# A change to a kernel

A Trainium2 kernel in raw Bass. Each change is traced through the code before it is run; then its result is given, and at the end why.

## The inputs

From the reference program:

~~~python
D_MODEL = 1024
BATCH = 1
SEQ = 256
DEPTH = 2
GRID_W = 64
CTX_LEN = 256
D_MIX = D_MODEL
HEAD_DIM = 64
ATT_W = D_MIX // 2
N_HEADS = ATT_W // HEAD_DIM
N_KV_HEADS = 2
GQA_GROUP = N_HEADS // N_KV_HEADS
KV_W = N_KV_HEADS * HEAD_DIM
CONV_W = D_MIX // 4
FOUR_W = D_MIX - ATT_W - CONV_W
FOUR_HEADS = 4
FOUR_HEAD_DIM = FOUR_W // FOUR_HEADS
CONV_K = 31
WINDOW = 128
BLOCK = 128
ROPE_BASE = 10000.0
EPS = 1e-6
NEG_INF = -1e30
SPLITS = (ATT_W, KV_W, KV_W, ATT_W, CONV_W, CONV_W, CONV_W, FOUR_W, FOUR_W)
IN_W = ATT_W + 2 * KV_W + ATT_W + 3 * CONV_W + 2 * FOUR_W
DEPTH_2 = 1
ROPE_THETA = 10000.0
RMS_EPS = 1e-6
Q_BLOCK = 128
A_HEADS = 8
A_KV_HEADS = 2
IDX_HEADS = 4
IDX_DIM = 64
TOPK_MAX = 256
B_PATTERNS = ((128, 1), (512, 4), (2048, 16))
B_N_GROUPS = 3
B_HEADS = 8
MEM_LEN = 256
M_HEADS = 4
M_HEAD_DIM = 128
BRANCH_WIDTH = 512
N_BRANCHES = 3
MOE_GROUPS = 4
EXPERTS_PER_GROUP = 4
N_EXPERTS = 16
MOE_TOPK = 2
EXPERT_HIDDEN = 512
IN_WIDTH = 6212
def setup_inputs(seed=0):
    out = dict(first_inputs(seed))
    for name, value in second_inputs(seed + 1).items():
        if name != "x":
            out[name + "_2"] = value
    return out
def setup_inputs(seed=0):
    import zlib
    import numpy as np
    out = dict(_drawn_inputs(seed))
    spreads = {}
    factors = {'attn_sink': 8.0,
     'conv_b': 3.333,
     'conv_ln_g': 4.75,
     'conv_ln_b': 3.989,
     'b_four': 4.503,
     'g_mem_2': 8.0,
     'b_gate_2': 2.725,
     'b_group_2': 29.84,
     'b_sub_2': 43.792,
     'g_final_2': 7.774,
     'g_ffn_2': 6.942}
    for name, (base, spread) in spreads.items():
        noise = np.random.default_rng([zlib.crc32(name.encode()), seed]).standard_normal(out[name].shape)
        drawn = base * np.exp(spread * noise) if base else spread * noise
        out[name] = jnp.asarray(drawn.astype(out[name].dtype))
    for name, factor in factors.items():
        out[name] = (out[name] * factor).astype(out[name].dtype)
    return out
~~~

## The kernel

This version passes the check below. Parts that the changes do not touch are left out, as marked.

~~~python
from contextlib import ExitStack
import numpy as np
import concourse.bass as bass
from concourse import mybir
ALU = mybir.AluOpType
ACT = mybir.ActivationFunctionType
AX = mybir.AxisListType
F32 = mybir.dt.float32
P = 128
D = 1024
KT = D // P
SEQ = 256
TT = SEQ // P
DEPTH = 2
HEADS, KVH, HD = 8, 2, 64
# ... lines 16 to 45 left out
SEQUENCE = (("gate", 0, 0, 4), ("ada", 1, 0, 2), ("gate", 1, 0, 4), ("ada", 1, 2, 2), ("gate", 2, 0, 4), ("ada", 2, 0, 2),
            ("gate", 3, 0, 4), ("ada", 2, 2, 2), ("gate", 4, 0, 4), ("gate", 5, 0, 4))
GATES_FROM = ADA_BLOCKS + sum(len(f) for f in FILLS)
FILL_STEPS = ([(what, x, 2 * q) for what, x, a, n in SEQUENCE for q in range(a, a + n)],
# ... lines 50 to 55 left out
    bank = 1 if what == "ada" or x == GATES - 1 else 0
    before = [fill_of(0, *f)[0] for f in FILLS[0][:n - ADA_BLOCKS] if (f[0] == "ada") == bank]
# ... lines 58 to 109 left out
def constants():
# ... lines 111 to 139 left out
    norm = 1.0 / np.sqrt(SEQ * HD)
# ... lines 141 to 154 left out
def build(nc, w_stream, ada_in, x_in, mem_in, cols_in, wfour_in, wsmall_in, c0_in, c1_in, c2_in, slots_in, mv_kept, mem_kept, slots, rows, out):
    ctx = ExitStack()
    with ctx:
# ... lines 158 to 167 left out
        NB = sb("NB", [P, 2048])
        RS, RI, SA = (NB[:, n:n + 512] for n in (0, 512, 1024))
# ... lines 170 to 280 left out
        lin_ready, lin_taken = sem("lin_ready"), sem("lin_taken")
# ... lines 282 to 287 left out
        sq_ready, sq_added = sem("sq_ready"), sem("sq_added")
# ... lines 289 to 292 left out
        NORMS = ["l0", "l1", "fin1", "mix"]
        ffn_in, ffn_scale, tk_ready, tk_in = (sem(n) for n in ("ffn_in", "ffn_scale", "tk_ready", "tk_in"))
        normed = {n: sem(f"normed_{n}") for n in NORMS}
        shifted = {n: sem(f"shifted_{n}") for n in ("l0", "l1")}
# ... lines 297 to 312 left out
        def col(name, i=0, n=1):
            a = COL[name][0] + i
            return cols[:, a:a + n]
        def t0(name):
            return c0[:, slice(*C0[name])]
# ... lines 318 to 324 left out
        def item(q, ks, mask, vs, bank, scale, sink=None, to=None, qs=None):
# ... lines 326 to 363 left out
        STAGES = {"l0": layer_items(0), "l1": layer_items(1), "abm": branch_a() + branch_b() + branch_m()}
        first, scored_first, n, extra = {}, {}, 0, 0
        for name, items in STAGES.items():
# ... lines 367 to 378 left out
        turn = {}
# ... lines 380 to 383 left out
        def _(pe):
            mm, tr = nc.tensor.matmul, nc.tensor.transpose
            at = {"lin": 0, "aux": 0, "block": 0, "sq": 0, "owed": 0, "open": 0}
            def lin_bank(key=None):
                n = at["lin"]
                if n >= 2:
                    pe.wait_ge(lin_taken, n - 1)
                at["lin"] += 1
                if key is not None:
                    turn[key] = n
                return lin[n % 2]
            def aux_bank(key=None):
# ... lines 396 to 399 left out
                if key is not None:
                    turn[key] = n
# ... lines 402 to 420 left out
            def product(dst, rhs, wait_k=None, order=range(KT)):
                w = block_of_weights()
                for n, k in enumerate(order):
                    if wait_k:
                        wait_k(n)
                    m = mm(dst, w[:, k, :], rhs(k), start=n == 0, stop=n == KT - 1)
# ... lines 427 to 430 left out
            def fill(layer, i):
                ns = 2 - layer
                if i < len(FILL_STEPS[layer]):
                    what, x, k0 = FILL_STEPS[layer][i]
                    n, b, taken = fill_of(layer, what, x)
                    bank = sc[:, b, 512:1024]
                    if k0 == 0:
                        pe.wait_ge(fill_taken, taken)
                        if n in (ADA_BLOCKS, ADA_BLOCKS + 2):
                            pe.wait_ge(four_taken, b + 1)
                    if what == "ada":
                        m = ada_step(bank, k0)
                    else:
                        if k0 == 0:
                            filling["w"] = block_of_weights()
                        for k in range(k0, k0 + PER_STEP[layer]):
                            m = mm(bank[:, 0:ns * SEQ], filling["w"][:, k, :], H[:, 0:ns, k, :],
                                   start=k == 0, stop=k == KT - 1)
                            if k < KT - 1:
                                frees(m)
                    if k0 + PER_STEP[layer] == KT:
                        m.then_inc(fill_ready, 1)
                if layer == 0 and i in ADA_TURNS:
# ... lines 454 to 466 stand in the diff
                    mm(bank[:, 0:SEQ], t0("ones_d"), SA[:, x * SEQ:(x + 1) * SEQ], start=True, stop=True).then_inc(lin_ready, 1)
            def memory_keys(layer, sums):
                pe.wait_ge(keys_in, 16 * (layer + 1))
                for x in range(2):
                    w = block_of_weights()
                    for k in range(KT):
                        m = mm(sc[:, x, 0:SEQ], w[:, k, :], H[:, 1, k, :], start=k == 0, stop=k == KT - 1)
                        if k < KT - 1:
                            frees(m)
                        if x == 0 and k == 5:
                            sums()
                    m.then_inc(keys_ready, 1)
            def projected_out(key, rhs, n, wait_k, order=range(KT)):
                for t in range(KT):
                    bank = aux_bank((*key, t))
                    product(bank[:, 0:n], rhs, wait_k if t == 0 else None, order).then_inc(aux_ready, 1)
            def ada_step(bank, k0):
                used_up = at["owed"]
                w = [block_of_weights().rearrange("p k m -> p (k m)") for _ in range(ADA_BLOCKS)]
                for k in range(2):
                    for j in range(ADA_BLOCKS):
                        m = mm(bank[32 * j:32 * j + 32, :], SC[:, k0 + k, :], w[2 * (j // 2) + k][:, j % 2 * 512:j % 2 * 512 + 512],
# ... lines 489 to 492 left out
            def ada_turned(chunk, rows):
                bank = aux_bank(("mod", chunk))
                for c in range(4):
                    m = tr(bank[:, c * P:(c + 1) * P], rows[:, c * P:(c + 1) * P], t0("ident"))
# ... lines 497 to 501 left out
            def token_tiles(key, tiles, after_all=None):
                w = [unit_of_weights() for _ in range(2)]
                for n, (src, tt, width) in enumerate(tiles):
                    bank = lin_bank((*key, n))
                    last = after_all is None and n == len(tiles) - 1
                    for k in range(KT):
                        m = mm(bank[:, 0:width], src[:, k, tt * P:(tt + 1) * P], w[k // 4][:, k % 4, 0:width],
                               start=k == 0, stop=k == KT - 1)
                        if last and k == 3:
# ... lines 511 to 513 left out
                    m.then_inc(lin_ready, 1)
                if after_all:
                    bank, n, rhs = after_all()
                    for k in range(KT):
                        m = mm(bank[:, 0:n], w[k // 4][:, k % 4, 384:512], rhs(k), start=k == 0, stop=k == KT - 1)
                        if k == 3:
                            m.then_inc(unit_free, 1)
                    m.then_inc(lin_ready, 1)
                at["owed"] += 1
            def turn_tile(key, n_done, v, n):
                pe.wait_ge(lin_taken, n_done + 1)
                bank = aux_bank(("turn", key))
                for j in range(n):
                    m = tr(bank[:, j * P:(j + 1) * P], SQ[:, v % 2, j * P:(j + 1) * P], t0("ident"))
                m.then_inc(aux_ready, 1)
            def attention(name, between):
                items, lag = STAGES[name], LAG[name]
                n_pairs = len(items) // 2
                for p in range(n_pairs + lag + 1):
                    if p < n_pairs:
# ... lines 534 to 537 left out
                        for n, k in enumerate(pair[0]["ks"]):
                            b = a + k.shape[-1]
                            for x, it in enumerate(pair):
                                m = mm(sc[:, x, a:b], it["qs"][n], it["ks"][n], start=True, stop=True, skip_group_check=True)
# ... lines 542 to 546 left out
                    if lag <= p < n_pairs + lag:
                        for i in (2 * (p - lag), 2 * (p - lag) + 1):
# ... lines 549 to 552 left out
                            for j in range(nk):
                                if j % 4 == 0:
                                    bank = lin_bank()
                                m = tr(bank[:, j % 4 * P:(j % 4 + 1) * P], buf[:, 1 + j * P:1 + (j + 1) * P], t0("ident"))
                                if j % 4 == 3 or j == nk - 1:
                                    m.then_inc(lin_ready, 1)
                            T_LAST[g] = at["lin"] - 1
                    for q in valued(p, n_pairs, lag):
                        a = 2 * q
                        pair, g = items[a:a + 2], first[name] + a
                        pe.wait_ge(lin_taken, T_LAST[g + 1] + 1)
# ... lines 564 to 567 left out
                        for x, j in turns if pair[0]["bank"][0] != pair[1]["bank"][0] else sorted(turns):
                            m = mm(bank[pair[x]["bank"]], pair[x]["vs"][j], PT[:, (g + x) % TURNED, j * P:(j + 1) * P],
                                   start=j == 0, stop=j == nk - 1)
                        m.then_inc(aux_ready, 1)
            def attended(name):
                pe.wait_ge(aux_taken, V_TURN[first[name] + len(STAGES[name]) - 1] + 1)
            def memory_values(banks, w, tt, ks):
                for k in ks:
                    if tt == 0 and k < 4:
                        pe.wait_ge(mem_scaled, k + 1)
                    m = mm(banks[tt][:, :], MG[:, k, tt * P:(tt + 1) * P], w[:, k % 4, :], start=k == 0, stop=k == KT - 1)
                return m
            def ada_block(b):
# ... lines 581 to 584 left out
                for k in range(KT):
                    c = 32 * (k % 4)
                    m = mm(bank[c:c + 32, :], SC[:, k, :], ADA0[2 * b + k // 4][:, k % 4, :], start=k < 4, stop=k >= 4)
                m.then_inc(fill_ready, 1)
            def ada_folded(b):
                bank = aux_bank(("mod", 0, b))
                pe.wait_ge(fill_taken, b + 1)
                for j in range(4):
                    m = mm(bank[:, 2 * j:2 * j + 2], S1[:, b, 1 + j * P:1 + (j + 1) * P], t0("fold"), start=True, stop=True)
# ... lines 594 to 596 left out
            banks = [lin_bank(("mv", tt)) for tt in range(TT)]
            w = unit_of_weights()
            for tt in range(TT):
                m = memory_values(banks, w, tt, range(4))
            m.then_inc(unit_free, 1)
            pe.wait_ge(c0_in_s, 16)
            pe.wait_ge(sq_added, KT - 1)
            for tt in range(TT):
                mm(sc[:, 0, tt:tt + 1], RS[:, tt * P:(tt + 1) * P], t0("ones_d")[:, 0:1], start=True, stop=True)
            mm(sc[:, 0, 256:512], t0("ones_d"), RS[:, 0:SEQ], start=True, stop=True).then_inc(first_ms, 1)
            w = unit_of_weights()
            memory_values(banks, w, 0, (4, 5))
            pe.wait_ge(sq_added, 2 * (KT - 1))
            at["sq"] = 2
            mm(sc[:, 1, 0:512], t0("ones_d"), SA[:, :], start=True, stop=True).then_inc(first_ms, 1)
            memory_values(banks, w, 0, (6, 7)).then_inc(lin_ready, 1)
            pe.wait_ge(silu_c, 1)
            ada_block(0)
            memory_values(banks, w, 1, (4, 5))
            ada_folded(0)
            memory_values(banks, w, 1, (6, 7)).then_inc(lin_ready, 1)
            at["owed"] += 1
            opened = [lin_bank(("l0", 0)), lin_bank(("l0", 1)), sc[:, 0, 0:512], sc[:, 1, 0:512]]
            w4 = [block_of_weights() for _ in range(4)]
            pe.wait_ge(first_root, 2)
            for b in range(ADA_BLOCKS):
                for t in range(4):
                    for k in (2 * b, 2 * b + 1):
                        shifted_both(k, 0)
                        m = mm(opened[t][:, :], w4[t][:, k, :], H[:, 0:2, k, :], start=k == 0, stop=k == KT - 1)
                    if b == ADA_BLOCKS - 1:
                        m.then_inc(lin_ready if t < 2 else open_ready, 1)
# ... lines 629 to 632 left out
            for layer in range(DEPTH):
                L = f"l{layer}"
                ns = 2 if layer == 0 else 1
                for t in TILES1[4:] if layer == 0 else TILES1:
# ... lines 637 to 639 left out
                    if t == GF + 1:
                        token_tiles((L, "tok"), [(H[:, s], tt, 384 if s < ns else P) for s in range(2) for tt in range(TT)],
                                    lambda: (lin_bank((L, GF + 1)), n, rhs))
                        continue
                    if layer == 0 and t == QQ:
                        pe.wait_ge(consts_in, 3 * 16)
                        for l in range(DEPTH):
                            pe.wait_ge(fill_taken, ADA_BLOCKS - 1 + l)
                            mm(sc[:, l, 512:1024], t1("bc"), wfour[:, l, :, :], start=True, stop=True).then_inc(four_ready, 1)
                            mm(lin_bank(("four", l))[:, :], t1("bs"), wfour[:, l, :, :], start=True, stop=True).then_inc(lin_ready, 1)
                    bank = lin_bank((L, t))
                    product(bank[:, 0:n], rhs,
                            (lambda k: shifted_both(k, 1)) if t == 0 else
                            (lambda k: pe.wait_ge(shifted[L], KT + k + 1)) if layer == 1 and t == KK else None).then_inc(lin_ready, 1)
                n = ns * SEQ
                pe.wait_ge(lin_taken, turn[L, "tok", 3] + 1)
                for s in range(ns):
                    bank = lin_bank((L, "dft", s))
                    for f in range(2):
                        for t in range(TT):
                            m = mm(bank[:, f * 256:(f + 1) * 256], FT[:, s * TT + t, f * P:(f + 1) * P], t1(f"dft{t}"), start=t == 0, stop=t == 1)
                    m.then_inc(lin_ready, 1)
                pe.wait_ge(conv_done, layer + 1)
                bank = aux_bank((L, "mean"))
                for t in range(2):
                    m = mm(bank[:, 0:n], t0("ones_c"), CV[:, t, 0:ns, :], start=t == 0, stop=t == 1)
                m.then_inc(aux_ready, 1)
                pe.wait_ge(lin_taken, turn[L, "dft", ns - 1] + 1)
                for t in range(2):
                    bank, c = aux_bank((L, "four", t)), slice(t * P, (t + 1) * P)
                    even, odd = slice(0, ns * (NYQ + 1)), slice(ns * (NYQ + 1), ns * SEQ)
                    for f in range(2):
                        mm(bank[:, even], WF[:, layer, 0, f, c], CS[:, 0:ns, f, 0:NYQ + 1], start=f == 0, stop=f == 1)
                    for f in range(2):
                        m = mm(bank[:, odd], WF[:, layer, 1, f, c], CS[:, 0:ns, f, NYQ + 1:], start=f == 0, stop=f == 1)
                    m.then_inc(aux_ready, 1)
                pe.wait_ge(conv_sq, layer + 1)
                bank = lin_bank((L, "var"))
                for t in range(2):
                    m = mm(bank[:, 0:n], t0("ones_c"), SQ[:, t, 0:n], start=t == 0, stop=t == 1)
                m.then_inc(lin_ready, 1)
                pe.wait_ge(roped, 5 * (layer + 1))
                pe.wait_ge(open_taken, 2)
                if layer:
                    pe.wait_ge(keys_taken, 2)
# ... lines 685 to 691 stand in the diff
                    if (t - BV) % 4 == 0:
                        token_tiles(("bv", (t - BV) // 4), [(HB[:, tt], 0, 512) for tt in range(TT)])
                    continue
                bank = lin_bank(("in2", t))
                product(bank[:, 0:SEQ], lambda k: H[:, 0, k, :],
                        (lambda k: pe.wait_ge(normed["mix"], k + 1)) if t == 0 else None).then_inc(lin_ready, 1)
                if t == AV + 13:
                    turn_tile(("in2", AV), turn["in2", AV], 0, TT)
                if t == BQ:
                    bank = aux_bank("iw")
                    for tt in range(TT):
                        for k in range(KT):
                            m = mm(bank[:, 4 * tt:4 * tt + 4], H[:, 0, k, tt * P:(tt + 1) * P], wsmall[:, k, 20:24],
                                   start=k == 0, stop=k == KT - 1)
                    m.then_inc(aux_ready, 1)
                if t == BQ + 2:
                    pe.wait_ge(roped, 5 * DEPTH + 8)
                    for tt in range(TT):
                        s, w = IDX_TURN + tt, P * (tt + 1)
                        pe.wait_ge(scores_taken, s - 1)
                        for h in range(4):
                            r = slice(h % 2 * HD, h % 2 * HD + HD)
                            a = h % 2 * 512 + h // 2 * w
                            m = mm(sc[:, s % 2, a:a + w], PR[r, AT[IQ] + h // 2, tt * P:(tt + 1) * P],
# ... lines 716 to 718 left out
            pe.wait_ge(lin_taken, turn["bv", 2, 1] + 1)
            pe.wait_ge(mv_in, 16)
            pe.wait_ge(aux_taken, turn["turn", ("in2", AV)] + 1)
            pe.wait_ge(idx_mask, 1)
            def gate(t, b):
                bank = lin_bank(("gate", t, b))
                product(bank[:, 0:SEQ], lambda k: H[:, 0, k, :]).then_inc(lin_ready, 1)
# ... lines 726 to 731 left out
            for mp in range(4):
                for n in range(max(EARLY, 6 * mp), 6 * mp + 6):
                    gate(*divmod(n, 3))
                if mp == 0:
                    turn["prefetch"] = at["block"] // UNIT + SLOTS
                    attended("abm")
                for b in range(3):
                    w = block_of_weights()
                    for i in range(2):
                        bank = aux_bank(("branch", 2 * mp + i, b))
                        for k in range(4):
                            m = mm(bank[:, 0:SEQ], w[:, 4 * i + k, :], Y[:, 4 * b + k, :], start=k == 0, stop=k == 3)
# ... lines 744 to 746 left out
            def logits_step(k):
                pe.wait_ge(ffn_in, k + 1)
                for tt in range(TT):
                    m = mm(lin[tt][:, 0:20], H[:, 0, k, tt * P:(tt + 1) * P], wsmall[:, k, 0:20], start=k == 0, stop=k == KT - 1)
# ... lines 751 to 753 left out
            def blank(key):
                mm(aux[turn[key] % 2][:, 0:256], t0("ident"), t0("tri"), start=True, stop=True)
            pe.wait_ge(lin_taken, at["lin"])
# ... lines 757 to 764 left out
            pe.wait_ge(aux_taken, turn["out2", KT - 2] + 1)
            blank(("out2", KT - 2))
            logits_step(KT - 1)
            at["sq"] += 1
            pe.wait_ge(sq_added, (KT - 1) * at["sq"])
            for x in range(TT):
                m = mm(sc[:, 1, x:x + 1], SA[:, x * P:(x + 1) * P], t0("ones_d")[:, 0:1], start=True, stop=True)
            m.then_inc(ffn_ms, 1)
            for tt in range(TT):
                if tt:
                    pe.wait_ge(aux_taken, turn["out2", KT - 1] + 1)
                    blank(("out2", KT - 1))
                    pe.wait_ge(ffn_root, 1)
                for k in range(KT):
                    m = tr(sc[:, tt, k * P:(k + 1) * P], H[:, 0, k, tt * P:(tt + 1) * P], t0("ident"))
                m.then_inc(tk_ready, 1)
            pe.wait_ge(aux_taken, turn["out2", KT - 1] + 1)
            blank(("out2", KT - 1))
            def residual(tt):
                for half in range(2):
                    bank = lin_bank()
                    for k in range(4):
                        m = tr(bank[:, k * P:(k + 1) * P], X[:, 0, 4 * half + k, tt * P:(tt + 1) * P], t0("ident"))
                    m.then_inc(lin_ready, 1)
# ... lines 789 to 792 left out
            one, before = t0("tri")[:, P:2 * P], t0("tri")[:, 0:P]
            mm(bank[:, 0:16], before, MK1[:, 0, :], start=True, stop=True)
            mm(bank[:, 16:32], before, MK1[:, 1, :], start=True, stop=False)
            mm(bank[:, 16:32], one, MK1[:, 0, :], start=False, stop=True).then_inc(aux_ready, 1)
            bank = aux_bank("counts")
            for tt in range(TT):
                m = mm(bank[:, 0:16], one, MK1[:, tt, :], start=tt == 0, stop=tt == 1)
            m.then_inc(aux_ready, 1)
            residual(1)
            turn["residual"] = at["lin"]
            pe.wait_ge(aux_taken, turn["places"] + 1)
            blank("places")
            def gather(halves=(0, 1)):
                for half in halves:
                    for k in range(4):
                        for tt in range(TT):
                            a = 4 * half + k
                            m = mm(sc[:, 0, a * P:(a + 1) * P], TK[:, tt, a * P:(a + 1) * P], SEL[:, tt, :],
# ... lines 811 to 816 left out
            pe.wait_ge(lin_taken, at["lin"])
            assert at["owed"] == 0
            def experts(i, late=0, last=False):
                def unit(j):
                    n = PAIR_UNITS * (i if isinstance(i, int) else PAIRS - 1 if last else PAIRS - 2) + j
                    w, landed, rounds = place_of(n)
                    if not last:
# ... lines 824 to 831 left out
                def both(bank, left, n_k, j0, done, between=None):
                    for j in range(n_k // 2):
# ... lines 834 to 836 left out
                        for k in (2 * j, 2 * j + 1):
                            for x in range(2):
                                c = slice(x * CAP, (x + 1) * CAP)
                                m = mm(bank[c, :], left[:, k, c], w(k % 2 * 2 + x), start=k == 0, stop=k == n_k - 1)
# ... lines 841 to 850 left out
                if last:
                    pe.wait_ge(e_sw, 1)
                    for tt in range(TT):
                        m = tr(sc[:, 1, tt * P:(tt + 1) * P], SW[:, tt, :], t0("ident"))
# ... lines 855 to 862 left out
                for k in range(4):
                    m = tr(aux[0][:, k * P:(k + 1) * P], SG[:, k * P:(k + 1) * P], t0("ident"))
                m.then_inc(e_turned, 1)
                if last:
                    for k in range(KT):
                        m = tr(lin[k // 4][:, k % 4 * P:(k % 4 + 1) * P], col("g_last", k).broadcast_to([P, P]), t0("ident"))
# ... lines 869 to 873 left out
                both(aux[0], HT, 4, 10, e_y, scattered_lo if last else None)
            def scattered(half):
                for tt in range(TT):
                    mm(sc[:, tt, half * 512:(half + 1) * 512], SWT[:, tt * P:(tt + 1) * P], YS[:, half * 512:(half + 1) * 512],
# ... lines 878 to 889 left out
            experts(last_pair, turns, last=True)
# ... lines 891 to 893 left out
        def _(sp):
# ... lines 895 to 910 left out
            full = turn["prefetch"] // SLOTS
# ... lines 912 to 915 left out
            for u in range(SLOTS * full, turn["prefetch"]):
                sp.wait_ge(unit_free, u - SLOTS + 1)
                load(u, u % SLOTS)
            sp.wait_ge(aux_ready, V_TURN[first["abm"] + len(STAGES["abm"]) - 1] + 1)
            for n in range(RING_AT - 2):
                sp.dma_start(ASIDE[n], w_stream[BASE + n].rearrange("p b n -> p (b n)")).then_inc(aside_in[n], 16)
            again = turn["prefetch"] // SLOTS + 1
            for u in range(turn["prefetch"], min(head, SLOTS * again)):
# ... lines 924 to 940 left out
            sp.wait_ge(aux_ready, turn["branch", KT - 1, 2] + 1)
# ... lines 942 to 946 left out
            sp.wait_ge(aux_ready, turn["out2", KT - 1] + 1)
# ... lines 948 to 951 left out
            sp.wait_ge(lin_ready, turn["residual"])
# ... lines 953 to 975 left out
        def _(act):
            fn = nc.scalar.activation
            at = {"lin": 0, "sq": 0, "warm": 0}
            def take():
                n = at["lin"]
                at["lin"] += 1
                act.wait_ge(lin_ready, n + 1)
                return lin[n % 2]
# ... lines 984 to 997 left out
            def warm_up(f):
                n = at["warm"]
                at["warm"] += 1
                fn(warm[:, n:n + 1], col("eps"), f)
            def squared_all(src, ns, ready, between={}):
                warm_up(ACT.Sqrt)
                for k in range(KT):
                    ready(k)
                    if k in between:
                        between[k]()
                    if k >= 2:
                        act.wait_ge(sq_added, (KT - 1) * at["sq"] + max(1, k - 2))
                    elif k == 0 and at["sq"]:
                        act.wait_ge(sq_added, (KT - 1) * at["sq"])
                    fn(SQ[:, k % 2, 0:ns * SEQ], src(k), ACT.Square).then_inc(sq_ready, 1)
                at["sq"] += 1
            def squares(name, src, ns, ready, between={}):
# ... lines 1015 to 1021 stand in the diff
                sinks = sum(x["sink"] is not None for n_, its in STAGES.items() for x in its if first[n_] < first[name])
                for p in range(n_pairs + lag + 1):
                    between(2 * p)
                    for x in range(2):
                        if lag <= p < n_pairs + lag:
                            i = 2 * (p - lag) + x
                            it, g = items[i], first[name] + i
                            if g >= TURNED:
                                act.wait_ge(aux_ready, V_TURN[g - TURNED] + 1)
                            for a in range(0, it["w"], 512):
                                b = min(a + 512, it["w"])
                                fn(PT[:, g % TURNED, a:b], take()[:, 0:b - a], ACT.Copy).then_inc(lin_taken, 1)
                        if p < n_pairs:
                            it, g = items[2 * p + x], first[name] + 2 * p + x
                            act.wait_ge(bias_ready, g + 1)
# ... lines 1037 to 1043 left out
                            fn(e, e, ACT.Exp, bias=ST[:, n, 1:2], scale=it["scale"],
# ... lines 1045 to 1048 left out
            def fill(layer, i):
                if i < len(FILL_STEPS[layer]) and FILL_STEPS[layer][i][2] + PER_STEP[layer] == KT:
                    what, x, _ = FILL_STEPS[layer][i]
                    n, b, _ = fill_of(layer, what, x)
                    act.wait_ge(fill_ready, n + 1)
                    bank = sc[:, b, 512:1024]
                    if what == "ada":
                        fn(SQ[:, x - 1, :], bank, ACT.Copy).then_inc(fill_taken, 1)
                    else:
                        ns = 2 - layer
                        fn(P1[:, GA + x, 0:ns, :], bank[:, 0:ns * SEQ], ACT.Copy).then_inc(fill_taken, 1)
# ... lines 1060 to 1062 left out
            fn(SC[:, :, 0:2], col("c", 0, 16).rearrange("p (k s) -> p k s", s=2), ACT.Silu).then_inc(silu_c, 1)
# ... lines 1064 to 1067 left out
            fn(RV[:, 0, :], sc[:, 0, 0:TT], ACT.Sqrt, bias=col("eps")).then_inc(first_root, 1)
            fn(RT[:, 0, :], sc[:, 0, 256:512], ACT.Sqrt, bias=col("eps")).then_inc(mem_root, 1)
            act.wait_ge(gains_made, 2)
            fn(GG[:, 1, :], GG[:, 0, :], ACT.Sqrt, bias=col("eps")).then_inc(gains_root, 1)
            act.wait_ge(first_ms, 2)
            fn(RS[:, :], sc[:, 1, 0:512], ACT.Sqrt, bias=col("eps")).then_inc(first_root, 1)
# ... lines 1074 to 1077 left out
            fn(MO[:, 0, :], take()[:, :], ACT.Copy, scale=RV[:, 1, 0:1]).then_inc(lin_taken, 1)
            ada_block(0)
            fn(MO[:, 1, :], take()[:, :], ACT.Copy, scale=RV[:, 1, 1:2]).then_inc(lin_taken, 1)
            for b in range(ADA_BLOCKS):
                act.wait_ge(mod_ready, b + 1)
                for k in (2 * b, 2 * b + 1):
                    act.wait_ge(normed["l0"], 2 * k + 2)
                    fn(H[:, 1, k, :], H[:, 1, k, :], ACT.Identity, bias=MOD[:, 0, k, 1:2], scale=GS[:, k, 1:2]).then_inc(shifted["l0"], 1)
                if b < ADA_BLOCKS - 1:
                    ada_block(b + 1)
                if b == 1:
                    act.wait_ge(lin_taken, TT)
# ... lines 1090 to 1095 left out
            def memory_again():
                act.dma_start(H[:, 1, :, :].rearrange("p k n -> p (k n)"), mem_kept).then_inc(keys_in, 16)
# ... lines 1098 to 1101 left out
            for layer in range(DEPTH):
                L = f"l{layer}"
                ns = 2 if layer == 0 else 1
                if layer == 1:
                    squares(L, lambda k: X[:, 0:2, k, :], 2, lambda k: act.wait_ge(aux_taken, turn["l0", "out", k] + 1))
                    act.wait_ge(gains_ready, 2)
                    for i, (k, s) in enumerate((k, s) for streams in NORM_ORDER[1] for k in range(KT) for s in streams):
                        act.wait_ge(normed[L], i + 1)
                        fn(H[:, s, k, :], H[:, s, k, :], ACT.Identity, bias=MOD[:, 1, k, s:s + 1],
                           scale=GS[:, k, s:s + 1]).then_inc(shifted[L], 1)
                if layer == 1:
                    copied_keys(0)
                for t in TILES1:
# ... lines 1115 to 1120 left out
                    if t == GF + 1:
                        act.wait_ge(mv_stored, 16)
                        act.wait_ge(mem_stored, 16)
                        for s in range(2):
                            for tt in range(TT):
                                x, bank = s * TT + tt, take()
# ... lines 1127 to 1129 left out
                                ins.then_inc(lin_taken, 1)
                        if layer == 1:
                            memory_again()
                    if layer == 0 and t == QQ:
                        for l in range(DEPTH):
                            act.wait_ge(four_ready, l + 1)
                            fn(WF[:, l, 0, :, :].rearrange("p f n -> p (f n)"), sc[:, l, 512:1024], ACT.Copy).then_inc(four_taken, 1)
                            fn(WF[:, l, 1, :, :].rearrange("p f n -> p (f n)"), take()[:, :], ACT.Copy).then_inc(lin_taken, 1)
                    if layer == 0 and t in (CA, CA + 1):
                        act.wait_ge(open_ready, t - CA + 1)
                        fn(P1[:, t, 0:2, :], sc[:, t - CA, 0:512], ACT.Copy).then_inc(open_taken, 1)
                        continue
                    bank = take()[:, 0:n * SEQ]
                    ins = fn(P1[:, t, 0:n, :], bank, ACT.Sigmoid if t < CA else ACT.Copy)
                    if t in ROPED1:
                        ins = half_turned(bank)
                    ins.then_inc(lin_taken, 1)
                n = ns * SEQ
                for s in range(ns):
                    fn(CS[:, s, :, :].rearrange("p f n -> p (f n)"), take()[:, :], ACT.Copy).then_inc(lin_taken, 1)
                warm_up(ACT.Sqrt)
# ... lines 1151 to 1163 stand in the diff
                            act.wait_ge(conv_norm, layer + 1)
                            for t in range(2):
                                v_ = CV[:, t, 0:ns, :]
                                fn(v_, v_, ACT.Silu, bias=col(f"ln_b{layer}", t), scale=col(f"ln_g{layer}", t)).then_inc(conv_act, 1)
                        g = P1[:, GA + k, 0:ns, :]
                        fn(g, g, ACT.Silu).then_inc(gates_act, 1)
                attention(L, between)
            act.wait_ge(aux_ready, V_TURN[first["l1"] + len(STAGES["l1"]) - 1] + 1)
            act.dma_start(MVT.rearrange("p t n -> p (t n)"), mv_kept).then_inc(mv_in, 16)
            warm_up(ACT.Sqrt)
            act.wait_ge(gains_root, 1)
            for k in range(KT):
                act.wait_ge(aux_taken, turn["l1", "out", k] + 1)
                if k >= 2:
                    act.wait_ge(sq_added, (KT - 1) * at["sq"] + max(1, k - 2))
                elif k == 0:
                    act.wait_ge(sq_added, (KT - 1) * at["sq"])
                fn(SQ[:, k % 2, 0:SEQ], X[:, 0, k, :], ACT.Square, scale=GG[:, 1, k:k + 1])
                fn(SQ[:, k % 2, SEQ:512], X[:, 0, k, :], ACT.Square).then_inc(sq_ready, 1)
            at["sq"] += 1
            fn(RS[:, 0:SEQ], take()[:, 0:SEQ], ACT.Sqrt, bias=col("eps_eps")).then_inc(lin_taken, 1)
            fn(RS[:, SEQ:512], take()[:, 0:SEQ], ACT.Sqrt, bias=col("eps")).then_inc(lin_taken, 1)
            act.dma_start(cb[:, 0:N_C2], c2_in).then_inc(c2_in_s, 16)
            copied_keys(1)
            for t in range(IN2):
                if t == AV:
                    fn(SQ[:, 0, 0:SEQ], take()[:, 0:SEQ], ACT.Copy).then_inc(lin_taken, 1)
                elif BV <= t < BV + 12:
                    if t % 4 < TT:
                        c = slice((t - BV) // 4 * 512, (t - BV) // 4 * 512 + 512)
                        fn(BVT[:, t % 4, c], take()[:, :], ACT.Copy).then_inc(lin_taken, 1)
                else:
                    bank, to = take()[:, 0:SEQ], PR[:, AT[t], :]
# ... lines 1197 to 1201 left out
                    ins.then_inc(lin_taken, 1)
# ... lines 1203 to 1209 left out
            for t in range(KT):
                for b in range(3):
                    g = GT(t, b)
                    if 3 * t + b < EARLY:
                        fn(g, g, ACT.Sigmoid, bias=col("b_gate", b * KT + t)).then_inc(gates_in, 1)
                    else:
                        fn(g, take()[:, 0:SEQ], ACT.Sigmoid, bias=col("b_gate", b * KT + t)).then_inc(lin_taken, 1)
            warm_up(ACT.Sqrt)
            for k in range(KT):
                act.wait_ge(aux_taken, turn["out2", k] + 1)
                if k >= 2:
                    act.wait_ge(sq_added, (KT - 1) * at["sq"] + max(1, k - 2))
                fn(SQ[:, k % 2, 0:SEQ], X[:, 0, k, :], ACT.Square).then_inc(sq_ready, 1)
                fn(H[:, 0, k, :], X[:, 0, k, :], ACT.Copy, scale=col("g_ffn", k)).then_inc(ffn_in, 1)
            at["sq"] += 1
            act.wait_ge(ffn_ms, 1)
            fn(RV[:, 0, :], sc[:, 1, 0:TT], ACT.Sqrt, bias=col("eps")).then_inc(ffn_root, 1)
# ... lines 1227 to 1231 left out
            for tt in range(TT):
                for half in range(2):
                    fn(XT[:, tt, half * 512:(half + 1) * 512], take()[:, :], ACT.Copy).then_inc(lin_taken, 1)
# ... lines 1235 to 1245 left out
            def experts(i, last=False):
                act.wait_ge(e_first, i + 1)
                fn(SG, lin[0][:, :], ACT.Silu).then_inc(e_silu, 1)
                if not last:
# ... lines 1250 to 1252 left out
                if not last:
# ... lines 1254 to 1259 left out
            experts(last_pair, last=True)
            warm_up(ACT.Sqrt)
# ... lines 1262 to 1268 left out
            for tt in range(TT):
                act.wait_ge(f_scale, tt + 1)
                act.wait_ge(squared, TT + tt + 1)
                fn(SS[:, 3, tt:tt + 1], SS[:, 1, tt:tt + 1], ACT.Sqrt, bias=SS[:, 2, tt:tt + 1], scale=1.0 / D).then_inc(f_rms, 1)
# ... lines 1273 to 1277 left out
        def _(pool):
# ... lines 1279 to 1283 left out
            for name in ("l0", "l1"):
                for i, it in enumerate(STAGES[name]):
# ... lines 1286 to 1315 left out
        def _(dve):
            v = nc.vector
            at = {"aux": 0, "step": 0, "sq": 0}
# ... lines 1319 to 1324 left out
            def take(key=None):
                n = at["aux"]
                assert key is None or turn[key] == n, (key, turn[key], n)
                at["aux"] += 1
                dve.wait_ge(aux_ready, n + 1)
                return aux[n % 2]
            def add_squares(ks, ns, total=SA):
                for k in ks:
                    if k < 1:
                        continue
                    n = (KT - 1) * at["sq"] + k
                    dve.wait_ge(sq_ready, KT * at["sq"] + k + 1)
                    if k > 1:
                        dve.wait_ge(sq_added, n - 1)
                    c = slice(0, ns * SEQ)
                    v.tensor_tensor(total[:, c], total[:, c] if k > 1 else SQ[:, 0, c], SQ[:, k % 2, c], ALU.add).then_inc(sq_added, 1)
                    if k == KT - 1:
# ... lines 1342 to 1349 stand in the diff
                    after(step(v.reciprocal(RI[:, c], RS[:, c])))
                    for k in range(KT):
                        for s in streams:
                            v.tensor_tensor(H[:, s, k, :], X[:, s, k, :], RI[:, s * SEQ:(s + 1) * SEQ],
                                            ALU.mult).then_inc(normed[L], 1)
                dve.wait_ge(normed[L], 2 * KT)
            def modulation(chunk):
                bank = take(("mod", chunk)).rearrange("p (c j s) -> p c j s", c=4, j=ADA_BLOCKS)
                tiles = slice(16 * chunk, 16 * (chunk + 1))
                for s in range(2):
                    ins = v.tensor_tensor(MODF[:, tiles, s].rearrange("p (j c) -> p c j", c=4), bank[:, :, :, s],
                                          col("b_ada0", 16 * chunk, 16).rearrange("p (j c) -> p c j", c=4), ALU.add)
                ins.then_inc(aux_taken, 1)
                dve.wait_ge(aux_taken, at["aux"])
            def modulation_of(b):
                two = [P, 2, 2]
                bank = take(("mod", 0, b))[:, 0:8].rearrange("p (j s) -> p j s", s=2)
                shift, scale = (slice(a + 2 * b, a + 2 * b + 2) for a in (0, KT))
                def wide(name, a):
                    return col(name, a, 2).rearrange("p (t o) -> p t o", o=1).broadcast_to(two)
# ... lines 1370 to 1375 left out
            def gains(layer):
                for s in range(2):
                    v.scalar_tensor_tensor(out=GS[:, :, s], in0=MOD[:, layer, KT:2 * KT, s], scalar=1.0,
                                           in1=col(f"norm_g{layer}", 0, KT), op0=ALU.add, op1=ALU.mult).then_inc(gains_ready, 1)
            ropes = [0]
            def rope(key, x, cos, sin, halves=False):
                b = ropes[0] % 2
                ropes[0] += 1
                dve.wait_ge(lin_taken, turn[key] + 1)
# ... lines 1385 to 1392 left out
            def attention(name, between=lambda i: None):
                items, lag = STAGES[name], LAG[name]
# ... lines 1395 to 1406 left out
                def read(p):
                    for i in (2 * p, 2 * p + 1):
                        it, s, g = items[i], scored_first[name] + i, first[name] + i
                        if i >= HELD or g >= HELD and name != "abm":
                            dve.wait_ge(lin_ready, T_LAST[g - HELD] + 1)
# ... lines 1412 to 1419 left out
                for p in range(n_pairs + lag + 2):
# ... lines 1421 to 1424 left out
                    for q in valued(p - 1, n_pairs, lag):
                        it = items[2 * q]
                        v.tensor_copy(it["to"], take()[:, 0:it["to"].shape[-1]]).then_inc(aux_taken, 1)
# ... lines 1428 to 1431 left out
            v.tensor_scalar(SK[:, :], col("sink", 0, 16), float(HD) ** 0.5, None, ALU.mult).then_inc(sinks_ready, 1)
            v.tensor_tensor(GG[:, 0, :], col("final_g", 0, KT), col("final_g", 0, KT), ALU.mult).then_inc(gains_made, 1)
            v.tensor_tensor(GG[:, 2, :], col("final_g", 0, KT), col("g_mix", 0, KT), ALU.mult).then_inc(gains_made, 1)
            for layer in range(DEPTH):
                L = f"l{layer}"
                ns = 2 if layer == 0 else 1
                n = ns * SEQ
                if layer == 0:
                    dve.wait_ge(mem_first, 16)
                    for k in range(KT):
                        v.tensor_scalar(MG[:, k, :], MR[:, k, :], col("g_mem", k), None, ALU.mult).then_inc(mem_scaled, 1)
                    add_squares(range(KT), 1, RS)
# ... lines 1444 to 1447 left out
                    for s in range(2):
                        n_inverse = step(v.reciprocal(RI[:, s * SEQ:(s + 1) * SEQ], RS[:, s * SEQ:(s + 1) * SEQ]))
                    for b in range(ADA_BLOCKS):
                        after(n_inverse)
                        for k in (2 * b, 2 * b + 1):
                            for s in range(2):
                                v.tensor_tensor(H[:, s, k, :], X[:, s, k, :], RI[:, s * SEQ:(s + 1) * SEQ], ALU.mult).then_inc(normed[L], 1)
                        modulation_of(b)
                        dve.wait_ge(normed[L], 4 * (b + 1))
# ... lines 1457 to 1459 left out
                        if b == 0:
                            dve.wait_ge(mem_root, 1)
                            inverted = step(v.reciprocal(RT[:, 1, :], RT[:, 0, :]))
                            dve.wait_ge(lin_ready, TT)
# ... lines 1464 to 1471 left out
                else:
                    dve.wait_ge(lin_taken, turn[L, CA + 1] + 1)
                dve.wait_ge(pads_ready, 1)
                last = {}
                for t in range(2):
                    last[t] = step(v.tensor_tensor(U[:, t, 0:ns, PAD:PAD + SEQ], P1[:, CA + t, 0:ns, :], P1[:, CB + t, 0:ns, :], ALU.mult))
                taps = [(k, t) for k in range(CONV_K) for t in range(2)]
                def conv(n_taps):
                    for _ in range(min(n_taps, len(taps))):
                        k, t = taps.pop(0)
                        after(last[t])
                        w, u = col(f"conv_w{layer}", t * CONV_K + k), U[:, t, 0:ns, k:k + SEQ]
                        if k == 0:
                            ins = v.tensor_scalar(CV[:, t, 0:ns, :], u, w, col(f"conv_b{layer}", t), ALU.mult, ALU.add)
# ... lines 1486 to 1488 left out
                        if taps:
                            last[t] = step(ins)
# ... lines 1491 to 1495 left out
                for t in ROPED1:
                    conv(9)
                    rope((L, t), P1[:, t, 0, :], t1("cos"), t1("sin"))
                conv(len(taps))
                bank = take((L, "mean"))
# ... lines 1501 to 1507 left out
                for t in range(2):
                    bank, y, b = take((L, "four", t)), YB[:, 6 + t, 0:ns, :], col(f"b_four{layer}", t)
# ... lines 1510 to 1516 left out
                def conv_normed():
                    dve.wait_ge(lin_taken, turn[L, "var"] + 1)
                    after(step(v.reciprocal(RI[:, 0:n], RS[:, 0:n])))
# ... lines 1520 to 1522 left out
                def between(p):
# ... lines 1524 to 1527 left out
                    n_pairs = len(STAGES[L]) // 2
# ... lines 1529 to 1537 left out
                attention(L, between)
# ... lines 1539 to 1551 left out
            for name, c, dst, gain in (("mix", slice(0, SEQ), H[:, 0], GG[:, 2, :]),
                                       ("fin1", slice(SEQ, 512), X[:, 0], col("final_g", 0, KT))):
                dve.wait_ge(lin_taken, turn[name] + 1)
# ... lines 1555 to 1558 left out
            dve.wait_ge(normed["fin1"], KT)
            for t in range(IN2):
# ... lines 1561 to 1564 left out
                elif t == AV + 13:
                    v.tensor_copy(AVT[:, :, :], take(("turn", ("in2", AV)))[:, 0:SEQ].rearrange("p (t n) -> p t n", t=TT)).then_inc(aux_taken, 1)
                if t == BQ - 1:
                    v.tensor_copy(IW[:, :, 0:4], take("iw")[:, 0:8].rearrange("p (t n) -> p t n", t=TT)).then_inc(aux_taken, 1)
# ... lines 1569 to 1601 left out
            for mp in range(4):
                for b in range(3):
                    for t in (2 * mp, 2 * mp + 1):
                        if 3 * t + b >= EARLY:
                            dve.wait_ge(lin_taken, turn["gate", t, b] + 1)
# ... lines 1607 to 1609 left out
                        v.tensor_tensor(g, take(("branch", t, b))[:, 0:SEQ], g, ALU.mult).then_inc(aux_taken, 1)
# ... lines 1611 to 1621 left out
            for t in range(KT):
                v.tensor_tensor(X[:, 0, t, :], take(("out2", t))[:, 0:SEQ], X[:, 0, t, :], ALU.add).then_inc(aux_taken, 1)
# ... lines 1624 to 1630 left out
            for tt in range(TT):
                v.scalar_tensor_tensor(out=RF["logits"][:, tt, :], in0=lin[tt][:, 0:20], scalar=RV[:, 1, tt:tt + 1],
                                       in1=col("b_route", 0, 20), op0=ALU.mult, op1=ALU.add).then_inc(logits_taken, 1)
# ... lines 1634 to 1685 left out
            v.tensor_reduce(CN[:, 0:1], take("counts")[:, 0:16], AX.X, ALU.max).then_inc(aux_taken, 1)
# ... lines 1687 to 1751 left out
            def experts(i, last=False):
# ... lines 1753 to 1760 left out
                if last:
                    dve.wait_ge(e_swt, 1)
                    v.tensor_copy(SWT, sc[:, 1, 0:SEQ]).then_inc(e_swt_in, 1)
                    dve.wait_ge(lin_taken, turn["residual"])
# ... lines 1765 to 1903 left out
~~~

## The check

Each version is built for the chip and then run in the instruction-level simulator with its race detector on. The run must end, and the outputs must be finite and agree with the reference within bounds. A version can fail by a data race, a semaphore race, a deadlock, NaN or inf, wrong values, a read of memory that it has not written, or a refusal by the build. The simulator fills memory that was never written with NaN and refuses most reads of bytes that still belong to an earlier tile.

## Change 1, to the kernel above

~~~diff
--- before.py
+++ after.py
@@ -454,13 +454,8 @@
                     c = ADA_TURNS[i]
                     pe.wait_ge(fill_taken, ADA_BLOCKS + FILLS[0].index(("ada", c)) + 1)
                     ada_turned(c, SQ[:, c - 1, :])
-            def mean_square(name, ns):
-                bank = lin_bank(name)
-                at["sq"] += 1
-                pe.wait_ge(sq_added, (KT - 1) * at["sq"])
-                mm(bank[:, 0:ns * SEQ], t0("ones_d"), SA[:, 0:ns * SEQ], start=True, stop=True).then_inc(lin_ready, 1)
-            def mean_squares_mix():
-                banks = [lin_bank("mix"), lin_bank("fin1")]
+            def mean_squares(*names):
+                banks = [lin_bank(name) for name in names]
                 at["sq"] += 1
                 pe.wait_ge(sq_added, (KT - 1) * at["sq"])
                 for x, bank in enumerate(banks):
@@ -685,7 +680,7 @@
                 attention(L, lambda i: fill(layer, i))
                 projected_out((L, "out"), lambda k: YB[:, k, 0:ns, :], n, lambda n: pe.wait_ge(gated, KT * layer + n + 1),
                               MIX_ORDER)
-                memory_keys(layer, mean_squares_mix if layer else lambda: mean_square("l1", 2))
+                memory_keys(layer, lambda: mean_squares(*(("mix", "fin1") if layer else ("norm0", "norm1"))))
             HB = H[:, 0].rearrange("p k (i two) -> p two k i", two=TT)
             for t in range(IN2):
                 if BV <= t < BV + 12:
@@ -1015,7 +1010,8 @@
                 squared_all(src, ns, ready, between)
                 if KT in between:
                     between[KT]()
-                fn(RS[:, 0:ns * SEQ], take()[:, 0:ns * SEQ], ACT.Sqrt, bias=col("eps")).then_inc(lin_taken, 1)
+                for s in range(ns):
+                    fn(RS[:, s * SEQ:(s + 1) * SEQ], take()[:, 0:SEQ], ACT.Sqrt, bias=col("eps")).then_inc(lin_taken, 1)
             def attention(name, between):
                 items, lag = STAGES[name], LAG[name]
                 n_pairs = len(items) // 2
@@ -1151,13 +1147,16 @@
                 fn(RS[:, 0:n], take()[:, 0:n], ACT.Sqrt, bias=col("eps")).then_inc(lin_taken, 1)
                 warm_up(ACT.Exp)
                 gate_steps = drain(len(STAGES[L]) // 2)
+                assert layer or len(FILL_STEPS[0]) <= 2 * (len(STAGES[L]) // 2)
                 def between(i):
-                    if i == 2 * (len(STAGES[L]) // 2) - 1:
+                    last = 2 * (len(STAGES[L]) // 2) - 1
+                    if i != last:
+                        fill(layer, i)
+                    if i == last + 2:
                         warm_up(ACT.Silu)
-                    fill(layer, i)
-                    if layer == 0 and i == len(FILL_STEPS[0]) - 1:
-                        memory_again()
-                    if i == 2 * (len(STAGES[L]) // 2):
+                        fill(layer, last)
+                        if layer == 0:
+                            memory_again()
                         act.wait_ge(fill_taken, ADA_BLOCKS + len(FILLS[0]) + layer * len(FILLS[1]))
                     for k in gate_steps.get(i, ()):
                         if k == 4:
@@ -1342,8 +1341,8 @@
                         at["sq"] += 1
             def norm_both(layer):
                 L = f"l{layer}"
-                dve.wait_ge(lin_taken, turn[L] + 1)
                 for streams in NORM_ORDER[layer]:
+                    dve.wait_ge(lin_taken, turn[f"norm{streams[-1]}"] + 1)
                     if streams == (1,):
                         dve.wait_ge(keys_ready, 2)
                     c = slice(streams[0] * SEQ, (streams[-1] + 1) * SEQ)
~~~

### Trace

1. The diff, in order.
- PE: `mean_square` and `mean_squares_mix` become `mean_squares(*names)`, one `lin_bank` per name. Touches `at["sq"]`, `sq_added`, `SA`, `lin_ready`.
- PE: `memory_keys` gets names `("norm0", "norm1")` for layer 0 and `("mix", "fin1")` for layer 1. Key `"l1"` is no longer set in `turn`.
- ACT `squares`: one root per stream into `RS[:, s*SEQ:(s+1)*SEQ]`, each with its own `take()` and `lin_taken` increment.
- ACT `between`: the fill of index `last`, the Silu warm-up, `memory_again` and the `fill_taken` wait move to `i == last + 2`; an assert is added.
- DVE `norm_both`: one wait per stream group, on `turn["norm{streams[-1]}"]`.

2. Bank turns in `mean_squares`. Let the first turn be n. `lin_bank("norm0")` waits `lin_taken >= n-1`; `lin_bank("norm1")` waits `lin_taken >= n`. Does ACT reach these counts before it needs the sums? All earlier turns belong to attention tiles, which ACT copies inside `attention`, before `squares`. Both waits are therefore met with no help from the new products. The wait `sq_added >= 7 * at["sq"]` depends on ACT squares and DVE additions, neither of which needs these banks. There is no cycle.

3. Products and takes. The retained loop issues `mm(bank[:, 0:SEQ], ones_d, SA[:, x*SEQ:(x+1)*SEQ], ...).then_inc(lin_ready, 1)`: x=0 reads columns 0:256 into bank n%2, x=1 reads 256:512 into the other. ACT waits n+1, roots bank n%2 to `RS[:, 0:256]`, then waits n+2 and roots the other bank to `RS[:, 256:512]`. For `ns=2` this gives two increments against two takes. Each access is [128, 256] fp32, 1024 bytes, inside one 2 KiB bank. While ACT reads the first, PE may write the second, but those are different banks, which the Trainium skill's PSUM page permits.

4. Does the extra turn break a hard-coded bank? After layer 0, `lin` parity shifts by one on both sides: PE counts in `at["lin"]`, ACT in its own `take`. `T_LAST`, `turn["residual"]` and keyed waits come from the PE count. The later fixed uses, such as `lin[tt]` for the logits and `lin[0]` in the experts, stand behind `pe.wait_ge(lin_taken, at["lin"])`. One place depends on more: `residual(0)` reuses lin banks that DVE read through `logits_taken`. The line that orders the first of those reuses is among 789 to 792, left out. If it waits for both logits tiles, parity is irrelevant; the printed lines show no fault.

5. `norm_both(1)`. `lin_taken` is incremented by ACT in turn order, so `turn["norm0"] + 1` is n+1, reached when the first root has finished. The reciprocal of stream 0 reads `RS[:, 0:256]` while ACT may write `RS[:, 256:512]`: disjoint bytes. For `streams == (1,)` the wait is n+2, then `keys_ready >= 2` before `H[:, 1]` is overwritten. For a joined group `(0, 1)`, `streams[-1]` is 1, so the later root is awaited. A reversed order `((1,), (0,))` also holds, since n+2 implies n+1.

6. Does an early start of stream 0 overwrite something still read? DVE writes `RI[:, 0:256]` and `H[:, 0]`. Memory keys read `H[:, 1]` only. PE's second product reads `SA[:, 256:512]`, a separate 512-column part of `NB`; DVE does not write `SA` here. Layer 0 fills, which read `H[:, 0:2]`, were awaited by ACT through `fill_ready` before the gates that lead to the output projection. Closed.

7. Names. `norm_both` was the printed reader of `turn["l1"]`, and it now uses the new keys. `turn[name]` for mix and fin1 still exists from layer 1. The generator is unpacked before the lambda runs inside the same iteration, so `layer` is right.

8. ACT fills in layer 0. `SEQUENCE` has gates 6*4 = 24 steps and ada 4*2 = 8, in all 32, indices 0 to 31. The layer must have at least 32 items for the assert; the old code took the fill of index 31 and then waited for the full count at `2 * n_pairs`, so all fills lay at or before that index. With 32 items `last` is 31, deferred to 33. Indices 3, 15 and 30 act as before. The step at 31 completes gate 5, `k0 + 2 == 8`.

9. Can deferring the take from 31 to 33 stall PE? In `fill`, its waits on `fill_taken` sit at a fill's `k0 == 0`, and at `ADA_TURNS`, which need ada blocks. Gate 5 is the last entry, so no later fill in layer 0 waits for it, and the ada blocks precede it. At p=16 PE turns probabilities into `lin` and waits for ACT's copies, which do not need gate 5. ACT waits at 33 for `fill_ready`, whose product PE issued at i=31. No cycle appears.

10. Is index 33 called? The printed loop shows `between(2 * p)`; the odd call is among the left-out lines 1045 to 1048. The old test `i == 2 * n_pairs - 1` shows that odd indices occur at p < n_pairs. Whether the odd call also stands for p = n_pairs is not shown. If absent, the gate 5 take and the memory load would never happen. The lines do not decide it; `gate_steps` running in the drain region makes a call there plausible.

11. `memory_again` writes `H[:, 1]` by DMA. Before it, `fill(layer, last)` waits `fill_ready`, so every PE fill read of H has finished. It precedes the `fill_taken` wait, but that wait concerns ACT's own writes to `P1`. PE waits `keys_in >= 16` for the data, later on its queue and after the gated projection. Ordered.

12. Gates at index 32. Do any Silu steps fall there, before the moved `fill_taken` wait? `drain` is left out. If gate 0 stood at 32, its `P1` copy was already awaited: PE's later gate fills in the same bank wait on `fill_taken`, and ACT waits on their `fill_ready`. Gates 0 to 3 are thus ordered; gate 5 would need index 32 to reach k=5. From 33 on, the wait precedes the steps in the same call. The table choice changes time only.

13. Layer 1: the old wait at `2 * n_pairs` shows its fills end by then too. The deferred index is handled at `last + 2`, followed by the full-count wait. In-place Silu follows it.

14. Weighing. No printed line yields a certain fault. The riskiest new access is the stream 0 reciprocal of `RS[:, 0:256]` beside ACT's second root, closed by the per-stream `lin_taken` wait and disjoint columns. What remains is the unseen calls and drain indices around 32 and 33, which could give a race or a hang. The forecast is a pass.

Verdict before the run: it passes the check (chance of passing: 77 in 100).

### Result

The version passed the check. It also gave the right result on a Trainium2 chip.

## Why change 1 passed

A near version deadlocked:

~~~text
DeadlockException: Deadlock detected!
simulate(): machine quiescent with 72 timeline(s) still parked — deadlock:
  core 0 I-4613: parked on SemWait { wait: SyncWait { sync_type: semaphore, id: 189, ant_name: Some("normed_l1"), wait_mode: sem_ge_imm, wait_value: Some(1), wait_reg: None }, receive_overhead_ns: 8 }
[cut]
~~~

From that version to this one:

~~~diff
--- before.py
+++ after.py
@@ -681,5 +681,5 @@
                 projected_out((L, "out"), lambda k: YB[:, k, 0:ns, :], n, lambda n: pe.wait_ge(gated, KT * layer + n + 1),
                               MIX_ORDER)
-                memory_keys(layer, lambda: mean_squares(*(("mix", "fin1") if layer else (("l1", 0), ("l1", 1)))))
+                memory_keys(layer, lambda: mean_squares(*(("mix", "fin1") if layer else ("norm0", "norm1"))))
             HB = H[:, 0].rearrange("p k (i two) -> p two k i", two=TT)
             for t in range(IN2):
@@ -1343,5 +1343,5 @@
                 L = f"l{layer}"
                 for streams in NORM_ORDER[layer]:
-                    dve.wait_ge(lin_taken, turn[L, streams[-1]] + 1)
+                    dve.wait_ge(lin_taken, turn[f"norm{streams[-1]}"] + 1)
                     if streams == (1,):
                         dve.wait_ge(keys_ready, 2)
~~~

`turn` is filled while the PE block is built, and the DVE block reads its final contents. A key used twice therefore keeps only its later turn.

In the near version the sums were stored under `("l1", 0)` and `("l1", 1)`. Layer 1's tile loop then calls `lin_bank((L, t))` with `L` equal to `"l1"`, so tiles 0 and 1 overwrite both entries.

DVE's wait on `turn[L, streams[-1]] + 1` thus asked for ACT's take of a layer 1 tile. That tile's product needs `shifted["l1"]`, which ACT increments only after `act.wait_ge(normed[L], i + 1)`, and DVE increments `normed` only after its own wait. This closes a cycle. The message fits: a wait on `normed_l1` for value 1 is likely ACT's first, with i = 0; the message does not name the engine.

Here `"norm0"` and `"norm1"` match no other printed key, so `dve.wait_ge(lin_taken, turn[f"norm{streams[-1]}"] + 1)` waits for the sums' own roots. ACT's loop supplies one `take()` and one `lin_taken` increment for each. Stream 0's reciprocal may then run beside the second root, on other columns of `RS`. The deciding rule, unique keys in `turn`, comes from the code. The two versions differ only in these keys.

The trace in hindsight. The forecast was right. Step 5 decided it: the values n+1 and n+2 match the two roots. It assumed that `turn` still held n and n+1 when DVE read it, and step 7 checked only that the new keys exist, not that no later `lin_bank` call reuses them.

Step 2 is false in "All earlier turns belong to attention tiles": the "dft" and "var" turns are earlier too, though the two waits reach only turns n-2 and n-1. Step 7 is false in "The generator is unpacked before the lambda runs": it is a conditional tuple, unpacked when the lambda runs. Since `memory_keys` calls `sums()` in the same iteration, `layer` is still right.

Steps 4, 10 and 12 rested on left-out lines, and step 9 assumed 16 pairs. The pass settles step 10's doubt about a hang and shows no race from step 12's indices in the simulator.

To carry over. When a kernel records turns in a build-time dictionary that another engine's block reads later, check each new key against every later key of the same form, such as `(L, t)`, as well as checking that the key exists.
